# A change to a kernel

A Trainium2 kernel in Tile. Each change is traced through the code before it is run; then its result is given, and at the end why.

## The inputs

From the reference program:

~~~python
D_MODEL = 1024
BATCH = 1
SEQ = 512
DEPTH = 1
CHUNK = 64
EPS = 1e-6
A_HEADS = 8
A_HEAD_DIM = 64
A_WIDTH = A_HEADS * A_HEAD_DIM
A_LEFT_CHUNKS = 8
A_MAX_REL = 128
B_HEADS = 8
B_KEY_DIM = 64
B_VAL_DIM = 64
B_KWIDTH = B_HEADS * B_KEY_DIM
B_VWIDTH = B_HEADS * B_VAL_DIM
C_HEADS = 8
C_Q_RANK = 256
C_KV_RANK = 128
C_NOPE = 64
C_ROPE = 32
C_V = 64
C_WIDTH = C_HEADS * C_V
C_QBLOCK = 128
ROPE_BASE = 10000.0
N_BRANCH = 3
BRANCH_WIDTH = 512
D_FF = 4 * D_MODEL
IN_SPLIT_SIZES = (A_WIDTH, A_WIDTH, A_WIDTH,
                  B_KWIDTH, B_KWIDTH, B_VWIDTH, B_VWIDTH,
                  C_Q_RANK, C_KV_RANK, C_ROPE,
                  N_BRANCH * D_MODEL)
IN_COLS = sum(IN_SPLIT_SIZES)
DEPTH_2 = 2
HEAD_DIM = 64
N_FOX_HEADS = D_MODEL // (2 * HEAD_DIM)
N_RET_HEADS = D_MODEL // (2 * HEAD_DIM)
FOX_WIDTH = N_FOX_HEADS * HEAD_DIM
RET_WIDTH = N_RET_HEADS * HEAD_DIM
MIX_WIDTH = FOX_WIDTH + RET_WIDTH
D_FF_2 = -(-8 * D_MODEL // (3 * 128)) * 128
CONV_WIDTH = 3
def setup_inputs(seed=0):
    out = dict(first_inputs(seed))
    for name, value in second_inputs(seed + 1).items():
        if name != "x":
            out[name + "_2"] = value
    return out
def setup_inputs(seed=0):
    import zlib
    import numpy as np
    out = dict(_drawn_inputs(seed))
    spreads = {}
    factors = {'rel_bias': 8.766,
     'mla_q_norm_g': 7.885,
     'mla_kv_norm_g': 6.112,
     'forget_bias_2': 25.696,
     'conv_b_2': 8.0,
     'ple_norm_w_2': 5.489,
     'hgrn_norm_g': 6.527}
    for name, (base, spread) in spreads.items():
        noise = np.random.default_rng([zlib.crc32(name.encode()), seed]).standard_normal(out[name].shape)
        drawn = base * np.exp(spread * noise) if base else spread * noise
        out[name] = __import__('jax').numpy.asarray(drawn.astype(out[name].dtype))
    for name, factor in factors.items():
        out[name] = (out[name] * factor).astype(out[name].dtype)
    return out
~~~

## The kernel

This version passes the check below. Parts that the changes do not touch are left out, as marked.

~~~python
import numpy as np
import concourse.bacc as _bacc
import concourse.bass as bass
import concourse.tile as _tile
from concourse import mybir
from concourse.bass_utils import run_bass_kernel_spmd as _run
F32 = mybir.dt.float32
F32R = mybir.dt.float32r
BF16 = mybir.dt.bfloat16
I32 = mybir.dt.int32
U8 = mybir.dt.uint8
AF = mybir.ActivationFunctionType
# ... lines 13 to 36 left out
KT = D // 128
NT = S // 128
# ... lines 39 to 50 left out
def _cody():
# ... lines 52 to 54 left out
    for bits in (8, 8, 8):
# ... lines 56 to 58 left out
        parts.append(float(p))
        rest -= p
    parts.append(float(np.float32(rest)))
    return parts
VEC = {}
# ... lines 64 to 85 left out
def _consts():
# ... lines 87 to 93 left out
    for s in (64, 32, 16, 8, 4, 2, 1):
        m = (kk // (2 * s) == qq // (2 * s)) & (kk % (2 * s) < s) & (qq % (2 * s) >= s)
        lev.append(m)
    lev.append(kk == qq)
# ... lines 98 to 112 left out
def host(I):
    A = {n: np.asarray(v) for n, v in I.items()}
    cst, lev, mmla, mcau, dec, rot, invf, sgn = _consts()
    o = {"cst": cst, "lev": lev, "mask": np.concatenate([mmla, mcau], axis=1), "dec": dec, "rot": rot}
# ... lines 117 to 124 left out
    cv = [
# ... lines 126 to 128 left out
    o["vec"] = np.ascontiguousarray(np.concatenate([
# ... lines 130 to 133 left out
        fb[0], fb[1], cv[0], cv[1], invf, sgn], axis=1))
# ... lines 135 to 177 left out
class Eng:
    def __init__(self, net, name, eng):
        self._net, self._name, self._eng = net, name, eng
    def __getattr__(self, op):
        f, net, name = getattr(self._eng, op), self._net, self._name
        def run(*a, **k):
# ... lines 184 to 186 left out
            ops = sum(isinstance(k.get(o), bass.AP) for o in ("scalar", "scale", "bias"))
# ... lines 188 to 205 left out
class Net:
# ... lines 207 to 209 left out
    def __init__(self, tc, I, out, stop=None, dbg=None):
        self.tc, self.nc, self.I, self.out = tc, tc.nc, I, out
# ... lines 212 to 215 left out
        self.busy = {"dv": 0.0, "ac": 0.0, "gp": 0.0}
        self.dv, self.ac, self.pl = Eng(self, "dv", self.nc.vector), Eng(self, "ac", self.nc.scalar), Eng(self, "gp", self.nc.gpsimd)
        self.live = {"g": 0, "tri": 0, "ps": 0, "wh": 0, "wl": 0}
# ... lines 219 to 223 left out
        self.raw, self.wh, self.wl = {}, {}, {}
    def run(self):
        tc = self.tc
        with (
            tc.tile_pool(name="const", bufs=1) as self.cp,
            tc.tile_pool(name="wraw", bufs=3) as self.wr,
            tc.tile_pool(name="wsp", bufs=4) as self.ws,
            tc.tile_pool(name="tri", bufs=self.NTRI) as self.trip,
            tc.tile_pool(name="g", bufs=self.NG) as self.gp,
            tc.tile_pool(name="pad", bufs=2) as self.pad,
            tc.tile_pool(name="sm", bufs=16) as self.sp,
            tc.tile_pool(name="dr", bufs=2, space=bass.MemoryType.DRAM) as self.dp,
            tc.tile_pool(name="ps", bufs=8, space=PSUM) as self.pp,
# ... lines 237 to 242 left out
    def w(self, *engs):
        return max(0.0, max(self.busy[e] for e in engs) - self.now) + self.LAT
    def sig(self, ev, *engs):
        ev.t = self.now + self.w(*engs)
    def spawn(self, gen, prio):
        self.procs.append([prio, gen, self.now])
    def drive(self):
        while self.procs or self.endp is not None:
# ... lines 251 to 289 left out
    def take(self, role, n, cap):
        while self.role.get(role, 0) + n > cap:
            yield lambda: self.role.get(role, 0) + n <= cap
        self.role[role] = self.role.get(role, 0) + n
    def give(self, role, n=1):
        self.role[role] -= n
    def _tile(self, kind, pool, shape, dt, name, margin):
        while self.live[kind] + 1 + margin > self.cap[kind]:
# ... lines 298 to 302 left out
    def g(self, name, dt=F32, margin=0):
        return self._tile("g", self.gp, [128, S], dt, name, margin)
    def tri(self, name, dt=F32):
        return self._tile("tri", self.trip, [128, 1280], dt, name, 0)
    def ps(self, name, margin=0):
        return self._tile("ps", self.pp, [128, S], F32, name, margin)
    def free(self, *ts):
        for t in ts:
            kind, _ = self.tags.pop(id(t))
            self.live[kind] -= 1
# ... lines 313 to 327 left out
        nc, cp, I = self.nc, self.cp, self.I
# ... lines 329 to 338 left out
    def consts2(self):
        nc, I = self.nc, self.I
        self.dv.tensor_copy(self.idb, self.ident)
        mk = yield from self.g("mk")
        self.pl.dma_start(out=mk[:, 0:256], in_=I["mask"])
# ... lines 344 to 355 left out
    def fill(self, upto=None):
        n = len(self.wq)
        while self.wdma < (upto or n) and self.wdma - max(self.wsl, BOOT) < 3:
            ap, cols = self.wq[self.wdma][:2]
            t = self.wr.tile([128, cols], F32, tag="raw", name="raw")
# ... lines 361 to 364 left out
    def whi(self):
# ... lines 366 to 368 left out
        raw = self.raw[j]
# ... lines 370 to 372 left out
        if j >= BOOT:
            self.ac.activation(t, raw, AF.Copy)
# ... lines 375 to 378 left out
    def wlo(self):
        nc, j = self.nc, self.wsl
        cols, m = (self.wq[j] + (0,))[1:3]
        raw = self.raw.pop(j)
# ... lines 383 to 395 left out
    def nextw(self):
        i, n = self.wi, len(self.wq)
        if self.booting:
            self.wi += 1
            return self.wh.pop(i), self.wl.pop(i)
        self.fill()
        while self.wsh < min(n, i + 4):
            self.whi()
            while self.wsl < min(self.wsh - 1, i + 3):
                self.wlo()
        while self.wsl < min(n, i + 3, self.wsh):
            self.wlo()
        self.wi += 1
        return self.wh.pop(i), self.wl.pop(i)
    def psr(self, role, cap, name):
        yield from self.take(role, 1, cap)
# ... lines 412 to 414 left out
    def free(self, *ts):
        for t in ts:
            kind, _ = self.tags.pop(id(t))
            if ":" in kind:
                kind, role = kind.split(":")
                self.give(role)
            self.live[kind] -= 1
# ... lines 422 to 424 left out
    def lin(self, ps, w, off, xs, start=True, stop=True):
# ... lines 426 to 434 left out
    def proj(self, chunks, xs, evac):
# ... lines 436 to 445 left out
        self.tasks.append(run)
    def narrow(self, w, m, xs, evac):
        self.wq.append((w, KT * m, m))
# ... lines 449 to 459 left out
        self.tasks.append(run)
    def group(self, w, cut, xs, evacs, late=1):
# ... lines 462 to 464 left out
        self.wq.append((w[:, :, hi - c:hi].rearrange("g p c -> p g c"), c * n))
        def run():
            x = xs()
            pss = []
            for j in range(n):
                ps = yield from self.psr("lin", max(n, self.lincap), "lin")
                yield from self.lin(ps, self.nextw(), 0, x[:-late], True, False)
                pss.append(ps)
# ... lines 473 to 476 left out
        self.tasks.append(run)
    def multi(self, chunk, parts):
        self.wq.append(chunk)
# ... lines 480 to 485 left out
        self.tasks.append(run)
    def call(self, fn):
# ... lines 488 to 490 left out
        self.tasks.append(run)
    def dve_mul(self, out, ps, rb, c=None):
# ... lines 493 to 496 left out
            self.dv.scalar_tensor_tensor(out=out, in0=ps, scalar=c, in1=rb, op0=ALU.mult, op1=ALU.mult)
    def split(self, src, X_, free=True):
        nc = self.nc
        X_.h = yield from self.g("xh", F32R)
        X_.l = yield from self.g("xl", F32R)
        self.ac.activation(X_.h, src, AF.Copy)
        yield self.w("ac")
        self.dv.tensor_tensor(out=X_.l, in0=src, in1=X_.h.bitcast(F32), op=ALU.subtract)
        if free:
            self.free(src)
        self.sig(X_.ev, "dv")
    def feed(self, N, k, x, gain, done=None):
        nc = self.nc
        X_ = N.xs[k]
        g = self.v(gain, k)
        X_.h = yield from self.g("xh", F32R)
        X_.l = yield from self.g("xl", F32R)
        self.ac.activation(X_.h, x, AF.Copy, scale=g)
        sq = yield from self.g("sq")
        self.ac.activation(sq, x, AF.Square)
        yield self.w("ac")
        self.dv.scalar_tensor_tensor(out=X_.l, in0=x, scalar=g, in1=X_.h.bitcast(F32), op0=ALU.mult, op1=ALU.subtract)
        self.sig(X_.ev, "dv")
        if done:
# ... lines 521 to 526 stand in the diff
        elif N.n < KT:
            self.pl.tensor_tensor(out=N.accs[0], in0=N.accs[0], in1=sq, op=ALU.add)
            self.free(sq)
        else:
# ... lines 531 to 536 stand in the diff
                self.nc.tensor.matmul(ps[:, n * t:n * t + n], a[:, 128 * t:128 * t + 128], rhs,
                                      start=j == 0, stop=j == len(accs) - 1)
                self.now += 20.0
    def rowsum(self, ps, a, n):
        w = a.shape[-1]
        for t in range(w // 128):
            self.tr(ps[:, 128 * t:128 * t + 128], a[:, 128 * t:128 * t + 128])
        yield 300.0
        r = self.sm(w // n, "rs")
        self.dv.tensor_reduce(out=r, in_=ps[:, :w].rearrange("p (t f) -> p t f", f=n), axis=AX.X, op=ALU.add)
        return r
    def powm(self, src, n, scale, eps):
        nc = self.nc
        ms = self.sm(n, "ms")
        self.dv.tensor_scalar(out=ms, in0=src, scalar1=scale, scalar2=eps, op0=ALU.mult, op1=ALU.add)
        yield self.w("dv")
        rt = self.sm(n, "rt")
        self.pl.tensor_tensor(out=rt, in0=ms, in1=self.neg[:, 0:n], op=ALU.pow)
        yield self.w("gp")
        return rt
    def bcast(self, rt, n=NT):
        nc = self.nc
        ps = yield from self.psr("po", 1, "bc")
        for t in range(NT):
# ... lines 561 to 563 left out
        self.ac.activation(rb, ps, AF.Copy)
# ... lines 565 to 567 left out
    def rstd(self, N, n=D, eps=EPS):
        yield N.sqev
        ps = yield from self.psr("po", 1, "cs")
        if len(N.accs) == 1:
            sums = yield from self.rowsum(ps, N.accs[0], 128)
        else:
            self.colsum(ps, N.accs, self.ones[:, 0:1], 1)
            sums = ps[:, 0:NT]
            yield 400.0
        self.free(*N.accs)
# ... lines 578 to 580 left out
        N.rt = yield from ms
        N.tev.t = self.now
        N.rb = yield from self.bcast(N.rt)
        N.ev.t = self.now
    def values(self, chunks, nks, N, vs, centred=False):
# ... lines 586 to 590 left out
        def run():
            yield from self.take("lin", NT, self.lincap)
            pss = []
            for t in range(NT):
                p = yield from self.ps("v")
                self.tags[id(p)] = ("ps:lin", p)
                pss.append(p)
            kk = -1
            for c in range(nch):
                while self.booting and self.wsl <= self.wi:
# ... lines 601 to 616 left out
        self.tasks.append(run)
    def vput(self, ps, N, t, vs, centred):
# ... lines 619 to 622 left out
        if centred:
# ... lines 624 to 626 left out
            self.dv.tensor_reduce(out=mu, in_=ph, axis=AX.X, op=ALU.add)
            self.dv.scalar_tensor_tensor(out=c.rearrange("p (h d) -> p h d", d=HD),
                                           in0=mu.rearrange("p (h o) -> p h o", o=1).to_broadcast([128, H, HD]),
                                           scalar=-1.0 / HD, in1=ph, op0=ALU.mult, op1=ALU.add)
# ... lines 631 to 635 left out
        for e in range(2):
            v = yield from self.g("vs", F32R)
            two.append(v)
            d = v.rearrange("p (h a d) -> p h a d", a=2, d=64)
            self.ac.activation(d[:, :, e], src[:, :, e], AF.Copy, scale=r)
# ... lines 641 to 648 left out
        if vs.n == NT:
            self.sig(vs.ev, "dv")
# ... lines 651 to 654 left out
    def pv(self, h, vs, ph, pl, evs, y, yev):
        nc = self.nc
        po = yield from self.psr("po", 1, "po")
        at = self.AT
        for j in range(NT):
            if evs is not None:
                yield evs[j]
            o = po[:, 128 * j:S]
# ... lines 663 to 666 left out
        self.spawn(self.pvout(h, po, y, yev), 0)
    def pvout(self, h, po, y, yev):
# ... lines 669 to 671 left out
        self.ac.activation(tl[a], po[b], AF.Copy)
        yield self.w("ac")
        self.dv.tensor_tensor(out=y[a], in0=po[a], in1=tl[a], op=ALU.add)
        self.free(po, tl)
        self.sig(yev, "dv")
    def stack(self, q, k):
        qh = yield from self.g("qh", F32R)
        self.ac.activation(qh, q.h, AF.Copy)
        qd, ks, ql = [], [], []
        for e in range(2):
            r, o = slice(64 * e, 64 * e + 64), slice(64 - 64 * e, 128 - 64 * e)
            ks.append((yield from self.g("ks", F32R)))
            self.ac.activation(ks[e][r], k.h[r], AF.Copy)
            ql.append((yield from self.g("ql", F32R)))
            self.pl.memset(ql[e][o].bitcast(F32), 0.0)
        yield self.w("ac")
        for e in range(2):
            r, o = slice(64 * e, 64 * e + 64), slice(64 - 64 * e, 128 - 64 * e)
            self.dv.tensor_tensor(out=ks[e][o], in0=k.h[r], in1=ks[e][r].bitcast(F32), op=ALU.subtract)
            qd.append((yield from self.g("qd", F32R)))
            self.pl.tensor_scalar(out=qd[e][r], in0=qh[r].bitcast(F32), scalar1=1.0, scalar2=1.0, op0=ALU.mult, op1=ALU.mult)
            self.ac.activation(qd[e][o], qh[r].bitcast(F32), AF.Copy)
        for e in range(2):
            r = slice(64 * e, 64 * e + 64)
            self.dv.tensor_tensor(out=ql[e][r], in0=q.h[r], in1=qh[r].bitcast(F32), op=ALU.subtract)
        self.free(qh, q.h, k.h)
        yield self.w("dv", "gp", "ac")
        return [[(qd[e], ks[e]), (ql[e], ks[e])] for e in range(2)], [[qd[0], ks[0], ql[0]], [qd[1], ks[1], ql[1]]]
    def head(self, h, qk, vs, y, yev, bias, mask, qdone, hdone):
        nc = self.nc
        yield from self.take("S", 1, TUNE["S"])
        P = yield from self.tri("P")
        po = (0, 128, 384, 768, 1280)
        pev = [Ev() for _ in range(NT)]
        for i in range(NT):
            w = 128 * (i + 1)
            ps = yield from self.psr("sc", 2, "sc")
            for j, (q, k) in enumerate(qk):
# ... lines 710 to 716 stand in the diff
        yield from self.take("T", 1, TUNE["T"])
        yield vs.ev
        ph = yield from self.tri("ph", F32R)
        pl = yield from self.tri("pl", F32R)
        evs = [Ev() for _ in range(NT)]
        at = self.AT
        yield pev[NT - 1]
        for j in range(NT):
            pt = yield from self.psr("pt", 1, "pt")
            for i in range(j, NT):
                self.tr(pt[:, 128 * (i - j):128 * (i - j) + 128], P[:, po[i] + 128 * j:po[i] + 128 * j + 128])
            self.spawn(self.hilo(pt, ph[:, at[j]:at[j + 1]], pl[:, at[j]:at[j + 1]], evs[j]), 0)
            yield None
        self.free(P)
        yield from self.pv(h, vs, ph, pl, evs, y, yev)
# ... lines 732 to 738 stand in the diff
            lg = yield from self.g("lg")
            src = lg[:, :w]
            self.dv.tensor_tensor_reduce(out=src, in0=ps[:, :w], in1=bias(w), scale=1.0, scalar=3.0e38,
                                           op0=ALU.add, op1=ALU.min, accum_out=m)
            self.free(ps)
            tmp = lg
        else:
            src = ps[:, :w]
            self.dv.tensor_reduce(out=m, in_=src, axis=AX.X, op=ALU.min)
            tmp = ps
        yield self.w("dv")
        sm = self.sm(1, "sum")
        self.ac.activation(p, src, AF.Exp, bias=m, scale=-1.0, accum_out=sm)
        self.free(tmp)
        yield self.w("ac")
# ... lines 754 to 761 stand in the diff
        src = ps[:, :w]
        self.ac.activation(h, src, AF.Copy)
        yield self.w("ac")
        self.dv.tensor_tensor(out=l, in0=src, in1=h.bitcast(F32), op=ALU.subtract)
        self.free(ps)
        self.sig(ev, "dv")
    def build(self):
        I = self.I
        self.lincap = 5
        self.endp = None
        self.N = N = Norm()
        self.spawn(self.load_x(N), 1)
        self.spawn(self.rstd(N), 1)
        self.macc = [None] * KT
        self.gl = {}
        self.mx = [X() for _ in range(KT)]
        ya, yb, yc = ([X() for _ in range(4)] for _ in range(3))
        C = self.branch_c(N, yc)
        self.branch_a(N, ya, C)
        if self.stop == "a":
            return self.dump(ya)
        C.pair(0)
        self.gates(0, TUNE["GA"] + TUNE["GB"], N)
        C.pair(1)
# ... lines 786 to 813 left out
        N2 = Norm()
        self.wout1(N2)
        if self.stop == "mix":
            return self.dump(self.x)
        self.ffn1(N2)
    def dump(self, tiles):
        def run():
            nc = self.nc
            for j, y in enumerate(tiles):
                if isinstance(y, X):
                    yield y.ev
                    t = yield from self.g("d")
                    self.dv.tensor_tensor(out=t, in0=y.h.bitcast(F32), in1=y.l.bitcast(F32), op=ALU.add)
# ... lines 827 to 836 left out
    def load_x(self, N):
# ... lines 838 to 841 left out
        self.ac.activation(self.sm(1, "t"), z[:, 0:1], AF.Copy)
        ps = yield from self.ps("z")
# ... lines 844 to 847 left out
        def x(k):
            t = yield from self.g("xin")
            nc.sync.dma_start(out=t, in_=self.I["xT"][k])
            ts.append(t)
# ... lines 852 to 865 left out
        for k in range(KT):
# ... lines 867 to 870 left out
            self.ac.activation(X_.h, ts[k], AF.Copy, scale=g)
            new = k < BOOT or k % 2
            if new:
                while j > max(2, self.wi + 1):
# ... lines 875 to 878 left out
            sq = yield from self.g("sq")
            self.ac.activation(sq, ts[k], AF.Square)
# ... lines 881 to 885 left out
            self.sig(X_.ev, "dv")
            self.free(ts[k])
            self.sqadd(N, sq)
        self.booting = False
        self.spawn(self.consts2(), 1)
    def qk(self, w, N, out, c=None):
        self.proj([(w, 1024)], lambda: N.xs, self.qkev(N, out, c))
    def qkev(self, N, out, c=None):
        def evac(ps):
# ... lines 895 to 898 left out
            self.sig(out.ev, "dv")
# ... lines 900 to 904 left out
    def heads(self, pr, q, k, vs, y, mk, mask, prio=2):
        for x in q + k:
            yield from self.need(x)
        if mk:
            yield from self.take("Q", 1, TUNE["Q"])
# ... lines 910 to 914 left out
        for e in range(2):
# ... lines 916 to 918 left out
            def qdone(e=e):
                self.free(*used[e])
                if mk and e:
                    self.give("Q")
# ... lines 923 to 926 left out
            self.spawn(self.head(2 * pr + e, qk[e], vs, t, e2[e], fn, mask, qdone, done), prio + pr)
# ... lines 928 to 930 left out
    def branch_a(self, N, ya, C):
        I, nc = self.I, self.nc
# ... lines 933 to 936 left out
        def mk(h):
# ... lines 938 to 940 left out
            yield self.w("gp") + TUNE["SD"]
# ... lines 942 to 953 left out
    def gate(self, n, m, N, out):
        def evac(ps):
# ... lines 956 to 961 left out
            self.sig(out.ev, "ac")
        self.proj([(self.I["w1"][23 + 8 * n + m], 1024)], lambda: N.xs, evac)
    def gates(self, n, upto, N):
        gs = self.gl.setdefault(n, [])
        while len(gs) < upto:
            gs.append(X())
# ... lines 968 to 971 left out
    def up(self, n, m, ys, gs, last=False):
        nc, macc = self.nc, self.macc
        def evac(j):
            def run(ps):
# ... lines 976 to 981 left out
                else:
                    eng = self.dv if last else self.pl
                    eng.tensor_tensor(out=macc[m + j], in0=macc[m + j], in1=g.h, op=ALU.add)
# ... lines 985 to 992 left out
    def wout1(self, N2):
# ... lines 994 to 1000 left out
        def evac(m):
            def run(ps):
                x = self.x[m] = yield from self.g("x")
                yield from self.need(xin[m])
                self.dv.tensor_tensor(out=x, in0=ps, in1=xin[m].h, op=ALU.add)
                self.free(ps, xin[m].h)
                yield self.w("dv")
                yield from self.feed(N2, m, x, "ffn")
# ... lines 1009 to 1015 left out
    def logsig(self, z, f, s, out):
        nc = self.nc
        self.dv.scalar_tensor_tensor(out=out, in0=f, scalar=-1.0, in1=s, op0=ALU.add, op1=ALU.add)
        self.pl.tensor_scalar(out=f, in0=f, scalar1=TINY, scalar2=1.0, op0=ALU.max, op1=ALU.min)
        yield self.w("dv", "gp")
        self.ac.activation(f, f, AF.Ln)
        yield self.w("ac")
        self.dv.tensor_tensor(out=f, in0=f, in1=z, op=ALU.min)
        self.dv.tensor_tensor(out=out, in0=f, in1=out, op=ALU.subtract)
        yield self.w("dv")
    def gnorm(self, o, eps):
        nc = self.nc
        sq = yield from self.g("sq")
        self.ac.activation(sq, o, AF.Square)
        yield self.w("ac")
        ps = yield from self.psr("po", 1, "gs")
        sums = yield from self.rowsum(ps, sq, HD)
        self.free(sq)
# ... lines 1034 to 1038 left out
        self.pl.tensor_scalar(out=ex.rearrange("p (a b) -> p a b", b=64),
                                in0=rt.rearrange("p (a b) -> p a b", b=1).to_broadcast([128, 2 * NT, 64]),
                                scalar1=1.0, scalar2=1.0, op0=ALU.mult, op1=ALU.mult)
        yield self.w("gp")
        pb = yield from self.psr("po", 1, "pb")
# ... lines 1044 to 1049 left out
    def silu(self, z):
# ... lines 1051 to 1053 left out
        self.pl.tensor_tensor(out=z, in0=z, in1=t, op=ALU.mult)
        self.free(t)
        yield self.w("gp")
# ... lines 1057 to 1059 left out
        I = self.I
# ... lines 1061 to 1069 left out
    def hgrn(self, pr, q, z, gz, vs, y):
# ... lines 1071 to 1073 left out
        yield from self.take("B", 1, 2)
# ... lines 1075 to 1081 left out
        self.ac.activation(k, z, AF.Sigmoid, scale=-1.0)
        yield self.w("ac")
        yield from self.logsig(z, f, k, pre)
        self.dv.tensor_tensor(out=suf, in0=pre, in1=z, op=ALU.subtract)
        self.free(f, z)
        yield self.w("dv")
        yield from self.take("Bl", 1, 2)
        dg = []
        for e in range(2):
            d = yield from self.g("dg")
            self.pl.memset(d, 0.0)
            dg.append(d)
# ... lines 1094 to 1098 left out
        self.dv.tensor_tensor(out=t, in0=q, in1=k, op=ALU.mult)
# ... lines 1100 to 1102 left out
        while s < S:
# ... lines 1104 to 1106 left out
            if s == 1:
                t = yield from self.g("t1")
                self.pl.memset(t, 0.0)
                yield self.w("gp")
# ... lines 1111 to 1113 left out
            elif s <= 64:
                yield from self.level(eq, ek, 6 - s.bit_length() + 1, dg)
                if s == 64:
                    yield from self.take("Bt", 1, 1)
                    for e in range(2):
                        hi.append((yield from self.tri("sh", F32R)))
                        lo.append((yield from self.tri("sl", F32R)))
# ... lines 1121 to 1137 left out
            fifo.pop(0)
# ... lines 1139 to 1143 left out
        self.give("Bl")
# ... lines 1145 to 1152 left out
        self.give("Bt")
# ... lines 1154 to 1160 left out
        self.dv.scalar_tensor_tensor(out=gz, in0=yv, scalar=self.v("hg"), in1=gz, op0=ALU.mult, op1=ALU.mult)
        self.dv.tensor_tensor(out=gz, in0=pb, in1=gz, op=ALU.mult)
        self.free(pb, yv)
        self.give("B")
        yield self.w("dv")
        yield from self.split(gz, y)
    def hlev(self, q, pre, suf, fifo):
        nc = self.nc
        s = 1
        while s < S:
            while len(fifo) > 1:
# ... lines 1172 to 1178 left out
            if s < 256:
# ... lines 1180 to 1185 left out
                self.dv.tensor_tensor(out=s4[:, :, 0], in0=s4[:, :, 0], in1=t2, op=ALU.add)
                self.dv.tensor_tensor(out=p4[:, :, 1], in0=p4[:, :, 1], in1=t1, op=ALU.add)
# ... lines 1188 to 1191 left out
            fifo.append((eq, ek, ev))
            yield self.w("dv")
            s *= 2
    def hmul(self, q, eq, ev):
        self.dv.tensor_tensor(out=eq, in0=q, in1=eq, op=ALU.mult)
        self.sig(ev, "dv", "ac")
# ... lines 1198 to 1201 left out
        ps = yield from self.psr("sc", 3, "sc")
# ... lines 1203 to 1209 left out
    def level(self, qt, kt, n, dg):
        nc = self.nc
        pss = []
        for e in range(2):
            pss.append((yield from self.psr("sc", 3, "sc")))
# ... lines 1215 to 1236 left out
    def dsplit(self, dg, hi, lo, cnt, done):
        nc = self.nc
        yield self.w("dv")
        for c in range(2):
            src = dg[:, 256 * c:256 * c + 256].rearrange("p (c j) -> p c j", c=2)
            a, b = (self.blocks(x, 896 * c, 512 - 256 * c, 2, 128) for x in (hi, lo))
            self.ac.activation(a, src, AF.Copy)
# ... lines 1244 to 1247 left out
        if cnt[0] == 3:
            self.sig(done, "dv")
    def rsplit(self, ps, hi, lo, arg, cnt, done):
# ... lines 1251 to 1254 left out
        self.ac.activation(a, src, AF.Copy)
        yield self.w("ac")
        self.dv.tensor_tensor(out=b, in0=src, in1=a.bitcast(F32), op=ALU.subtract)
        self.free(ps)
        cnt[0] += 1
        if cnt[0] == 3:
            self.sig(done, "dv")
    def xadd(self, m, ps, nxt=None):
        self.dv.tensor_tensor(out=self.x[m], in0=ps, in1=self.x[m], op=ALU.add)
# ... lines 1264 to 1267 left out
    def ffn1(self, N2):
        I = self.I
        self.call(lambda: setattr(self, "lincap", 6))
        self.spawn(self.rstd(N2), 1)
        def hid(X_):
            def run(ps):
                nc = self.nc
                t = yield from self.g("h")
                yield N2.ev
                self.dve_mul(t, ps, N2.rb)
# ... lines 1278 to 1282 left out
        N = Norm()
        N1 = Norm()
        for half in range(2):
            hs = [X() for _ in range(16)]
            for m in range(16):
                self.proj([(I["wf1"][16 * half + m], 1024)], lambda: N2.xs, hid(hs[m]))
            if half:
                self.call(lambda: self.nfree(N2))
# ... lines 1291 to 1295 left out
        self.call(lambda: self.free(N2.rb))
# ... lines 1297 to 1304 left out
    def fin1(self, N1, N, m):
        nc, x = self.nc, self.x[m]
        sq = yield from self.g("sq")
        self.ac.activation(sq, x, AF.Square)
        yield self.w("ac")
        self.sqadd(N1, sq)
        self.dv.tensor_scalar(out=x, in0=x, scalar1=self.v("fin1", m), scalar2=None, op0=ALU.mult)
        yield self.w("dv")
        yield from self.feed(N, m, x, "attn0")
    def fin1_chain(self, N1, N):
        nc = self.nc
        rs = []
        for n in (N1, N):
            yield n.sqev
            ps = yield from self.psr("po", 1, "cs")
            sums = yield from self.rowsum(ps, n.accs[0], 128)
            self.free(*n.accs)
# ... lines 1322 to 1325 left out
        self.dv.tensor_tensor(out=ms, in0=sums, in1=r1, op=ALU.mult)
        self.dv.tensor_tensor(out=ms, in0=ms, in1=r1, op=ALU.mult)
        rt = yield from self.powm(ms, NT, 1.0 / D, EPS)
        self.dv.tensor_tensor(out=rt, in0=rt, in1=r1, op=ALU.mult)
        N.rt = rt
        yield self.w("dv")
        N.tev.t = self.now
        N.rb = yield from self.bcast(rt)
        N.ev.t = self.now
# ... lines 1335 to 1346 left out
    def layer(self, i, N):
        I, nc = self.I, self.nc
# ... lines 1349 to 1359 left out
        def mk(h):
# ... lines 1361 to 1363 left out
            yield self.w("gp") + TUNE["SD"]
# ... lines 1365 to 1367 left out
            if pr:
                self.qk(I["w2"][i, pr], N, q, -0.125)
                self.qk(I["w2"][i, 4 + pr], N, k)
            self.spawn(self.heads(pr, [q], [k], vf, yf[pr], mk, self.mcau), 1)
        rot = X()
        self.call(lambda: self.spawn(self.rot_load(rot), 1))
        gz = [X() for _ in range(4)]
        def retqk(pr):
            q, k = X(), X()
            self.rotary(I["w2"][i, 8 + pr], N, q, None, rot)
            self.rotary(I["w2"][i, 12 + pr], N, k, 0.125, rot)
            self.spawn(self.ret(pr, q, k, gz[pr], vr, yr[pr]), 7 + pr)
        for o in TUNE["ORD"].split():
            if o == "V":
                self.values([I["wv2"][i, 1, c] for c in range(4)], 2, N, vr, True)
            elif o[0] == "f":
                foxqk(int(o[1]))
            elif o[0] == "r":
                retqk(int(o[1]))
            else:
                self.qk(I["w2"][i, 16 + int(o[1])], N, gz[int(o[1])])
        self.call(lambda: self.nfree(N))
        if self.stop == f"fox{i}":
            return self.dump(yf)
# ... lines 1392 to 1397 stand in the diff
        self.ple_proj(i, 0, pp)
        for half, ys in ((0, yf), (1, yr)):
            ev = [lambda ps, m=m, half=half: self.wout2(i, m, ps, N2 if half else None) for m in range(KT)]
            g = 5 * half
            if g:
                self.group(I["wo2"][i, 0:g], (512, 1024), lambda ys=ys: ys, ev[0:g])
            for m in range(g, KT):
                self.proj([(I["wo2"][i, m][:, 512 * half:512 * half + 512], 512)], lambda ys=ys: ys, ev[m])
            self.call(lambda ys=ys: [self.free(y.h, y.l) for y in ys])
        self.call(lambda: self.free(N.rb, *rot.h))
        if self.stop == f"m{i}":
            return self.dump(self.x)
        N3 = Norm()
        self.ffn2(i, N2, N3, pp)
        if self.stop == f"f{i}":
            return self.dump(self.x)
        N4 = Norm()
        self.ple(i, N3, pp, N4)
        return N4
    def xout(self, m):
        self.xd[m] = self.dp.tile([128, S], F32, tag=f"xd{m}", name="xd", bufs=1)
        self.nc.sync.dma_start(out=self.xd[m], in_=self.x[m])
        self.free(self.x[m])
        self.x[m] = None
    def xback(self, m):
        def run():
            while self.xd[m] is None:
# ... lines 1425 to 1430 left out
    def wout2(self, i, m, ps, N2):
        if N2 is None:
            yield self.xev[m]
        yield from self.xadd(m, ps, (lambda m: self.feed(N2, m, self.x[m], f"ffn{i}")) if N2 else None)
    def fgate(self, i, ps, N, cum):
        nc = self.nc
        ts = []
        for n in ("z", "f", "s", "cum"):
            ts.append((yield from self.g(n)))
        z, f, s_, c = (t[0:32] for t in ts)
        self.ac.activation(f, ps[32:64], AF.Copy)
        yield self.w("ac")
        self.dv.tensor_tensor(out=z, in0=ps[0:32], in1=f, op=ALU.add)
# ... lines 1444 to 1447 left out
        self.pl.tensor_scalar(out=z, in0=z, scalar1=1.0, scalar2=self.v(f"fb{i}")[0:32], op0=ALU.mult, op1=ALU.add)
        yield self.w("gp")
        self.ac.activation(f, z, AF.Sigmoid)
        self.ac.activation(s_, z, AF.Sigmoid, scale=-1.0)
# ... lines 1452 to 1455 left out
        while s < S:
            p4 = c.rearrange("p (b u s) -> p b u s", u=2, s=s)
            t1 = p4[:, :, 0, s - 1:s].to_broadcast([32, S // (2 * s), s])
            self.pl.tensor_tensor(out=p4[:, :, 1], in0=p4[:, :, 1], in1=t1, op=ALU.add)
            s *= 2
        yield self.w("gp")
        cum.h = self.dp.tile([H, S], F32, tag="cd", name="cd")
        self.pl.dma_start(out=cum.h, in_=c[0:H])
        self.free(ts[3])
        cum.ev.t = self.now + 2500.0
    def rot_load(self, rot):
        ts = []
        for j in range(2):
            t = yield from self.g("rot")
            self.pl.dma_start(out=t, in_=self.I["rot"][j])
            ts.append(t)
        rot.h = ts
        rot.ev.t = self.now + 3000.0
    def rotary(self, w, N, out, c, rot):
        def evac(ps):
# ... lines 1476 to 1488 left out
            yield self.w("dv", "gp")
            self.dv.tensor_tensor(out=a, in0=a, in1=b, op=ALU.add)
            self.free(b)
            out.h = a
            self.sig(out.ev, "dv")
        self.proj([(w, 1024)], lambda: N.xs, evac)
    def ret(self, pr, q, k, gz, vs, y):
# ... lines 1496 to 1499 left out
        yield from self.take("R", 1, TUNE["R"])
        decs = []
        for e in range(2):
            decs.append((yield from self.g("dec")))
            self.pl.dma_start(out=decs[e], in_=self.I["dec"][2 * pr + e])
        there = self.now + self.w("gp") + TUNE["SD"]
        yield from self.take("Q", 1, TUNE["Q"])
# ... lines 1507 to 1510 left out
        for e in range(2):
# ... lines 1512 to 1525 left out
            if e:
                self.give("Q")
# ... lines 1528 to 1532 left out
        self.give("R")
        pb = yield from self.gnorm(yv, GN_EPS)
        self.dv.tensor_tensor(out=yv, in0=yv, in1=pb, op=ALU.mult)
# ... lines 1536 to 1539 left out
        self.dv.tensor_tensor(out=gz, in0=yv, in1=gz, op=ALU.mult)
# ... lines 1541 to 1543 left out
    def decay(self, ps, w, dec, h, l, ev):
# ... lines 1545 to 1547 left out
        self.dv.tensor_tensor(out=t2, in0=ps[:, :w], in1=dec[:, :w], op=ALU.mult)
        self.free(ps)
        yield self.w("dv")
        self.ac.activation(h, t2, AF.Copy)
        yield self.w("ac")
        self.dv.tensor_tensor(out=l, in0=t2, in1=h.bitcast(F32), op=ALU.subtract)
        self.free(t)
        self.sig(ev, "dv")
    def ple_proj(self, i, half, out):
        nc, I = self.nc, self.I
# ... lines 1558 to 1564 left out
            for k in range(2):
                self.spawn(load(k), 1)
        def evac(m):
            def run(ps):
                out[m].h = yield from self.g("pp")
                self.ac.activation(out[m].h, ps, AF.Copy)
                self.free(ps)
                self.sig(out[m].ev, "ac")
            return run
        self.tasks.insert(len(self.tasks) - 5, self._wrap(start))
        m = 4 * half
        self.multi((I["wpp"][i, half], 1024), [(256 * j, lambda: ps2, evac(m + j)) for j in range(4)])
        self.call(lambda: [self.free(x.h, x.l) for x in ps2])
    def _wrap(self, fn):
        def run():
            fn()
            yield None
        return run
    def ffn2(self, i, N, N3, pp):
        I = self.I
        nf = FF2 // 128
        cv = VEC[f"cv{i}"]
        self.call(lambda: setattr(self, "lincap", 6))
        self.spawn(self.rstd(N), 1)
        def conv(m, cx):
            def run(ps):
                nc = self.nc
                ap = self.pad.tile([128, S + 2], F32, tag="pad", name="pad")
                c = yield from self.g("cv")
                self.pl.memset(ap[:, 0:2], 0.0)
                yield N.ev
                self.dve_mul(ap[:, 2:], ps, N.rb)
                self.free(ps)
                wj = [self.vec[:, cv + nf * j + m:cv + nf * j + m + 1] for j in range(4)]
                yield self.w("dv")
                self.ac.activation(c, ap[:, 2:], AF.Identity, scale=wj[2], bias=wj[3])
                yield self.w("ac")
                for j in (1, 0):
                    self.dv.scalar_tensor_tensor(out=c, in0=ap[:, j:j + S], scalar=wj[j], in1=c, op0=ALU.mult, op1=ALU.add)
                yield self.w("dv")
                self.ac.activation(c, c, AF.Gelu)
                cx.h = c
                self.sig(cx.ev, "ac")
            return run
        def gate(cx, X_):
            def run(ps):
                nc = self.nc
                t = yield from self.g("gt")
                yield N.ev
                self.dve_mul(t, ps, N.rb)
                self.free(ps)
                yield cx.ev
                self.dv.tensor_tensor(out=t, in0=t, in1=cx.h, op=ALU.mult)
                self.free(cx.h)
                yield self.w("dv")
                yield from self.split(t, X_)
            return run
        ev = []
        for part, (lo, hi) in enumerate(((0, 16), (16, nf))):
            hs = [X() for _ in range(hi - lo)]
            for m in range(lo, hi):
                cx = X()
                ev += [conv(m, cx), gate(cx, hs[m - lo])]
                if m == 1:
                    self.group(I["wup"][i][0:4], (0, 1024), lambda: N.xs, ev, 2)
                elif m > 1:
# ... lines 1631 to 1642 left out
    def ple(self, i, N, pp, N4):
        nc, I = self.nc, self.I
        self.spawn(self.rstd(N), 1)
        def evac(m):
            def run(ps):
# ... lines 1648 to 1656 left out
                self.dv.tensor_tensor(out=self.x[m], in0=self.x[m], in1=g, op=ALU.add)
# ... lines 1658 to 1661 left out
                else:
                    sq = yield from self.g("sq")
                    self.ac.activation(sq, self.x[m], AF.Square)
# ... lines 1665 to 1667 left out
                    self.sqadd(N4, sq)
                    if m == KT - 3:
                        self.sig(N4.sqev, "gp")
# ... lines 1671 to 1680 left out
    def last(self, chunks, N, pp, N4):
# ... lines 1682 to 1684 left out
        def fin(m, ps, g, sq, c, ev):
# ... lines 1686 to 1693 left out
            self.dv.tensor_tensor(out=x[m][:, cs], in0=x[m][:, cs], in1=g[:, cs], op=ALU.add)
            yield self.w("dv")
            self.ac.activation(sq[:, cs], x[m][:, cs], AF.Square)
            yield self.w("ac")
            yield N4.sqev
            acc = N4.accs[0]
            if m < KT - 1:
                self.pl.tensor_tensor(out=acc[:, cs], in0=acc[:, cs], in1=sq[:, cs], op=ALU.add)
                self.sig(ev, "gp")
                return
            yield ev
            self.dv.tensor_tensor(out=acc[:, cs], in0=acc[:, cs], in1=sq[:, cs], op=ALU.add)
# ... lines 1706 to 1713 left out
            for k in range(KT):
                if c == 0 and k % 2 == 0:
                    outs.append((yield from self.tri("out")))
# ... lines 1717 to 1728 left out
        def run():
            w = [self.nextw(), self.nextw()]
            g, sq = [], []
            for m in (KT - 2, KT - 1):
                g.append((yield from self.g("g")))
                sq.append((yield from self.g("sq")))
                yield from self.need(pp[m])
            yield from self.need(N)
            for c in range(2):
                cs = slice(half * c, half * c + half)
                ev = Ev()
                for j in range(2):
# ... lines 1741 to 1748 left out
                    self.spawn(fin(KT - 2 + j, ps, g[j], sq[j], c, ev), 0)
        self.tasks.append(run)
class BranchC:
    def __init__(self, net, N, yc):
        self.n, self.N, self.yc = net, N, yc
# ... lines 1754 to 1760 left out
        n, I = self.n, self.n.I
# ... lines 1762 to 1768 left out
    def krev(self, ps):
# ... lines 1770 to 1772 left out
        n.ac.activation(t, ps[0:64], AF.Copy)
        yield n.w("ac")
        n.dv.tensor_tensor(out=t, in0=ps[64:128], in1=t, op=ALU.add)
# ... lines 1776 to 1778 left out
        n.sig(o.ev, "dv")
    def tables(self):
        n = self.n
        nc, dv = n.nc, n.dv
        pi = yield from n.g("pi", I32)
        n.pl.dma_start(out=pi, in_=n.I["pos"].partition_broadcast(128))
# ... lines 1785 to 1792 left out
        dv.tensor_scalar(out=Ct, in0=r, scalar1=n.v("invf"), scalar2=None, op0=ALU.mult)
        yield n.w("dv")
        dv.tensor_scalar(out=kq, in0=Ct, scalar1=float(0.5 / np.pi), scalar2=MAGIC, op0=ALU.mult, op1=ALU.add)
        yield n.w("dv")
        dv.tensor_scalar(out=kq, in0=kq, scalar1=MAGIC, scalar2=None, op0=ALU.subtract)
        cur = Ct
        for c in _cody():
            yield n.w("dv")
            dv.scalar_tensor_tensor(out=r, in0=kq, scalar=-c, in1=cur, op0=ALU.mult, op1=ALU.add)
            cur = r
        yield n.w("dv")
        dv.tensor_scalar(out=r, in0=r, scalar1=-PI_LO, scalar2=PI_LO, op0=ALU.max, op1=ALU.min)
        yield n.w("dv")
        n.ac.activation(St, r, AF.Sin)
        dv.scalar_tensor_tensor(out=kq, in0=r, scalar=-1.0, in1=r, op0=ALU.mult, op1=ALU.max)
        yield n.w("ac", "dv")
        dv.tensor_scalar(out=kq, in0=kq, scalar1=-1.0, scalar2=float(np.pi / 2), op0=ALU.mult, op1=ALU.add)
        dv.tensor_scalar(out=St, in0=St, scalar1=n.v("sgn"), scalar2=None, op0=ALU.mult)
# ... lines 1811 to 1814 left out
        n.sig(self.tab.ev, "ac")
    def norm(self, N, lat, gain, width):
        n = self.n
        nc = n.nc
        N.accs = []
        for j, o in enumerate(lat):
# ... lines 1821 to 1824 left out
            sq = yield from n.g("sq")
            n.ac.activation(sq, o.h, AF.Square)
            n.ac.activation(X_.h, o.h, AF.Copy, scale=g)
# ... lines 1828 to 1830 left out
            N.accs.append(sq)
            n.sig(X_.ev, "dv")
        n.sig(N.sqev, "dv")
        yield from n.rstd(N, width)
    def krope(self):
# ... lines 1836 to 1842 left out
        n.dv.tensor_tensor(out=t[64:96], in0=t[64:96], in1=Ct[64:96], op=ALU.mult)
        n.dv.tensor_tensor(out=t[96:128], in0=t[96:128], in1=St[96:128], op=ALU.mult)
        yield n.w("dv")
        n.ac.activation(k[64:96], t[96:128], AF.Copy)
        yield n.w("ac")
        n.dv.tensor_tensor(out=k[64:96], in0=t[64:96], in1=k[64:96], op=ALU.add)
        n.free(t)
        self.kro.h = k
        n.sig(self.kro.ev, "dv")
    def shared(self):
        n, I = self.n, self.n.I
        n.values([I["wcv"]], 1, self.Nk, self.vs)
        def evac(g):
            def run(ps):
# ... lines 1857 to 1869 left out
                yield n.w("dv", "gp")
                n.dv.tensor_tensor(out=t, in0=t, in1=u, op=ALU.add)
                n.free(u)
                self.qr[g].h = t
                n.sig(self.qr[g].ev, "dv")
# ... lines 1875 to 1877 left out
    def pair(self, pr):
        n, I = self.n, self.n.I
        q, k = [X(0), X(0)], [X(0), X(0)]
        def evac(out, N, c):
            def run(ps):
# ... lines 1883 to 1889 left out
                for e in range(2):
                    if out is q:
# ... lines 1892 to 1894 left out
                        n.ac.activation(out[e].h[64:96], x.h[r:r + 32], AF.Copy)
                    else:
                        yield from n.need(self.kro)
                        n.pl.tensor_scalar(out=out[e].h[64:96], in0=self.kro.h[64:96], scalar1=1.0, scalar2=1.0,
                                                op0=ALU.mult, op1=ALU.mult)
                    n.sig(out[e].ev, "dv", "ac" if out is q else "gp")
                if out is q:
                    if pr % 2:
                        n.free(x.h)
                self.left -= 0.5
                if self.left == 0:
                    n.free(self.kro.h, *self.tab.h)
                    n.free(self.Nq.rb, self.Nk.rb)
                    n.nfree(self.Nq)
                    n.nfree(self.Nk)
            return run
        xq, xk = (lambda: self.Nq.xs[0:2]), (lambda: self.Nk.xs[0:1])
        n.multi((I["wcp"][pr], 384), [(0, xq, evac(q, self.Nq, -C_SCALE)), (256, xk, evac(k, self.Nk, None))])
        n.spawn(n.heads(pr, q, k, self.vs, self.yc[pr], None, n.mmla, 6), 1)
class X:
    def __init__(self, s=None):
        self.h = self.l = None
        self.ev = Ev()
        self.s = slice(0, 96) if s == 0 else None
class Norm:
# ... lines 1920 to 1926 stand in the diff
    def __init__(self):
        self.t = [None] * NT
        self.n = 0
        self.left = H
        self.ev = Ev()
_INS = ["cst", "lev", "mask", "dec", "rot", "xT", "pT", "pos", "ext", "vec", "w1", "wv1", "wcp", "wcr", "wcv", "wbr",
        "wo1", "wf1", "wf2", "w2", "w2f", "wfg", "wkr", "wv2", "wo2", "wup", "wdn", "wpg", "wpp"]
def kernel(**inputs):
    o = host(inputs)
    nc = _bacc.Bacc("TRN2", target_bir_lowering=False, num_devices=1)
    ins = {}
    for n in _INS:
        ins[n] = nc.dram_tensor(n, o[n].shape, mybir.dt.from_np(o[n].dtype), kind="ExternalInput").ap()
    out = nc.dram_tensor("out_0_dram", (KT, 128, S), F32, kind="ExternalOutput").ap()
    with _tile.TileContext(nc) as tc:
        Net(tc, ins, out).run()
    r = _run(nc, [{n: o[n] for n in _INS}], core_ids=[0])
    y = np.asarray(r.results[0]["out_0_dram"]).reshape(D, S)
    return np.ascontiguousarray(y.T).reshape(1, S, D)
~~~

## The check

Each version is built for the chip and then run in the instruction-level simulator with its race detector on. The run must end, and the outputs must be finite and agree with the reference within bounds. A version can fail by a data race, a semaphore race, a deadlock, NaN or inf, wrong values, a read of memory that it has not written, or a refusal by the build. The simulator fills memory that was never written with NaN and refuses most reads of bytes that still belong to an earlier tile. Tile gives a tile its slot at its first write; tiles of one tag take their slots in the order in which the code first writes them, while other ready work may be reordered; a deadlock over slots is found when the kernel is built. The race detector takes semaphore waits and drains, with what follows from them, as order. Queue order serves between TensorE's matmuls and transposes, except in the row-tile case below; on another engine it does not order a compute instruction's write after an earlier compute instruction's read, whatever the distance. It also counts as data races, when nothing orders them, two engines on one PSUM bank and 32-partition quadrant, reads included; two matmuls from different row tiles of one tiling mode into one bank and quadrant; and two Pool instructions in which different Q7 cores both read or both write the same 16 partitions, the cores being counted from each operand's start partition. A wait on an engine's compute instruction covers its earlier compute instructions. Most reads of SBUF or PSUM bytes last written under another tensor's name are refused, padding included.

## Change 1, to the kernel above

~~~diff
--- before.py
+++ after.py
@@ -521,6 +521,11 @@
             done()
         self.sqadd(N, sq)
     def sqadd(self, N, sq):
+        if N.defer:
+            N.defer.append(sq)
+            if len(N.defer) == KT + 1:
+                self.spawn(self.sqsum(N), 0)
+            return
         N.n += 1
         if N.n == 1:
             N.accs = [sq]
@@ -531,6 +536,16 @@
             self.dv.tensor_tensor(out=N.accs[0], in0=N.accs[0], in1=sq, op=ALU.add)
             self.free(sq)
             self.sig(N.sqev, "dv")
+    def sqsum(self, N):
+        yield self.w("dv")
+        a = N.defer.pop(1)
+        while len(N.defer) > 1:
+            sq = N.defer.pop(1)
+            self.pl.tensor_tensor(out=a, in0=a, in1=sq, op=ALU.add)
+            self.free(sq)
+            yield self.w("gp")
+        N.accs = [a]
+        self.sig(N.sqev, "gp")
     def colsum(self, ps, accs, rhs, n):
         for t in range(NT):
             for j, a in enumerate(accs):
@@ -710,7 +725,7 @@
                 self.mm(ps[:, :w], q[:, 128 * i:w], k[:, :w], j == 0, mask is None and j == len(qk) - 1)
             if mask is not None:
                 self.mm(ps[:, 128 * i:w], self.idb, mask, False, True)
-            self.spawn(self.soft(ps, w, P[:, po[i]:po[i + 1]], bias, pev[i]), 0)
+            self.spawn(self.soft(ps, w, P[:, po[i]:po[i + 1]], bias, pev[i], bias and mask), 0)
             yield 300.0
         qdone()
         self.give("S")
@@ -732,7 +747,7 @@
         self.free(ph, pl)
         self.give("T")
         hdone()
-    def soft(self, ps, w, p, bias, ev):
+    def soft(self, ps, w, p, bias, ev, mask):
         nc = self.nc
         m = self.sm(1, "m")
         if bias is not None:
@@ -754,8 +769,12 @@
         r = self.sm(1, "r")
         self.dv.reciprocal(r, sm)
         yield self.w("dv")
-        self.pl.tensor_scalar(out=p, in0=p, scalar1=r, scalar2=1.0, op0=ALU.mult, op1=ALU.mult)
-        self.sig(ev, "gp")
+        if mask:
+            self.ac.activation(p, p, AF.Copy, scale=r)
+            self.sig(ev, "ac")
+        else:
+            self.pl.tensor_scalar(out=p, in0=p, scalar1=r, scalar2=1.0, op0=ALU.mult, op1=ALU.mult)
+            self.sig(ev, "gp")
     def hilo(self, ps, h, l, ev, after=None):
         nc = self.nc
         w = h.shape[-1]
@@ -1392,6 +1411,7 @@
         if self.stop == f"ret{i}":
             return self.dump(yr)
         N2 = Norm()
+        N2.defer = [None]
         pp = [X() for _ in range(KT)]
         self.xev = [Ev() for _ in range(KT)]
         self.call(lambda: [self.spawn(self.xback(m)(), 1) for m in range(KT)])
@@ -1920,7 +1940,7 @@
     def __init__(self):
         self.xs = [X() for _ in range(KT)]
         self.n = 0
-        self.accs = None
+        self.accs = self.defer = None
         self.sqev, self.tev, self.ev = Ev(), Ev(), Ev()
         self.rt = self.rb = None
 class Vals:
~~~

### Trace

1. The hunks in order.
 - `sqadd` gains an early path. If `N.defer` is truthy it appends `sq`, spawns `sqsum` when the length is `KT + 1`, and returns. This touches pool `g`.
 - `sqsum` is new: Pool adds over the kept tiles, then `N.accs` and `N.sqev`.
 - `head` passes `bias and mask` to `soft`.
 - `soft` takes a sixth parameter, `mask`.
 - Its last scaling of `p` (part of a `tri` tile) runs on ScalarE when `mask` is truthy, else on Pool as before.
 - `layer` sets `N2.defer = [None]`.
 - `Norm.__init__` sets `defer` to None.

2. Which norms take the new path? `self.accs = self.defer = None` gives every norm a falsy `defer`. Only `N2.defer = [None]` in `layer` is truthy, since a list of one None has length 1. N1, N3, N4, the N made in `ffn1`, the norm of `load_x` and the N2 made in `build` keep the old body; those of BranchC do not call `sqadd`. In `layer`, `wout2(i, m, ps, N2 if half else None)` feeds N2 only in the second half, once for each of the 8 values of m, as D = 1024 gives `KT` = 8.

3. Counts in `sqadd`. The first feed makes the list [None, s0], length 2, and returns. The fifth makes it 6. The eighth makes it 9 = `KT + 1`, and one `sqsum` is spawned. No ninth call comes, so it is spawned once, and the list stays truthy throughout.

4. Counts in `sqsum`. `a = N.defer.pop(1)` takes the first tile and leaves None and 7 tiles. The first trip leaves length 7, a middle trip (the fourth) leaves 4, the seventh leaves 1 and the loop ends. Seven adds plus the initial tile cover all eight squares. Index 1 never takes the None. The sum has the old order, feed by feed; only the last add moves from VectorE to Pool, in float32. The value should agree to rounding.

5. Are the squares written before they are read? In `feed`, `self.ac.activation(sq, x, AF.Square)` is emitted before `self.sqadd(N, sq)`, and `sqsum` emits its reads only after the eighth call. Each square is a whole [128, S] tile, so no byte of it is unwritten. The ACT-to-Pool dependency lies on named tiles and Tile makes the semaphores.

6. The Pool chain: each add reads `a`, which the previous Pool add wrote. The Trainium skill's GPSIMD page warns that consecutive Pool instructions are not a barrier between Q7 cores where one core reads partitions another wrote. Here all operands are full [128, S] tiles starting at partition 0, so core k reads and writes the same 16 partitions in every add. Tile also records the dependency on `a`. Both inputs are in SBUF, which Pool may read. No conflict arises.

7. Who waits for the result? `ffn2` spawns `self.rstd(N)`, whose first line is `yield N.sqev`. The old signal in the VectorE branch is skipped for N2. Does anything else set it? `N.accs = [a]` followed by `self.sig(N.sqev, "gp")` closes that: the list is set before the event gets its time. `len(N.accs) == 1` then holds and `rowsum` reads `a`. `self.free(*N.accs)` releases `a`, which is still registered because the loop freed only the other seven. `N.n` stays 0; no printed reader outside `sqadd` consults it.

8. Can the driver stick on `g` capacity? Formerly about two squares were live; now up to eight are. At the last feed the printed holders are roughly 8 of `x`, 16 of `xh`/`xl`, 8 squares, up to 8 of `yr`, 4 of `pp`, 2 of `rot` and 1 of `rb`: about 47. Conv and gate evacuations waiting for `N.ev` add a few, but by then `yr` goes. `NG` is in lines left out, so this cannot be closed as a number. A cycle needs a holder that waits on space. `sqsum` allocates nothing and needs only the eight feeds; the feeds each need three tiles. The attention phase before it holds the norm's 16 input tiles, value tiles for two branches, stacks, `yf` and `yr`, and `x` is spilled by `xout` for it, which suggests that peak is the larger one. No shortage is shown.

9. Does the freeing order fit Tile slots? Each `self.free(sq)` follows the add that reads `sq` in code, so a later `g` tile's first write stands after the last access of the one released. That gives no backward edge.

10. `bias and mask`: with `bias` None the result is None, so the Pool path remains. With a `bias` function the result is the mask itself. Fox heads pass `mk` and `self.mcau`, so they take ScalarE. The `mk` call of `branch_a` is in lines left out; with no mask it stays on Pool. `if mask:` tests an access pattern's truth value, an ordinary object as far as the lines show. Either branch computes the same product, so a different truth value would change only the engine.

11. The new instruction: `self.ac.activation(p, p, AF.Copy, scale=r)`. Is a [128, 1] pointer scale allowed with Copy? `feed` uses this form, and the Trainium skill's ScalarE page gives scale as an immediate or a per-partition operand, with out = func(scale·in + bias). `r` is written by `self.dv.reciprocal(r, sm)` before, under its own name. `p` is SBUF float32 of the same width: `po` differences are 128, 256, 384 and 512, equal to `w`.

12. Order around it. The earlier ScalarE Exp writes `p`, and the Copy reads it on the same engine; Tile records this RAW. In place, input and output coincide element by element. The transposes in `head` read `P` after `yield pev[NT - 1]`, which now gets its time from `self.sig(ev, "ac")`. That event only orders emission, and could an earlier row i be emitted late? Only the last row's event is awaited, as before. Row 3 is spawned last, but rows run independently; moving the masked rows to ScalarE keeps each row's generator yields the same, and the emission of the scaling still comes after the same `yield self.w("dv")`. A row would have to lag row 3, spawned about 300 or more later, for the transposes to be emitted first. The signal's wait estimate follows the engine used. Nothing printed pushes row 0 behind row 3.

13. `sm` slots: `m`, `sum` and `r` are made at the same points, and the reader of `r` is emitted at the same point, only on another engine. The rotation of 16 is untouched. The only printed call of `soft` passes six arguments.

14. Weighing: counts, events, values and operands all close. What remains is the hidden `g` cap with six more squares live, and a timing shift in the driver. The riskiest new access is the Pool read of squares held across eight feeds; it is closed by `if len(N.defer) == KT + 1:` together with the Square emitted before `sqadd`. The forecast is a pass, with a slot deadlock as the main alternative.

Verdict before the run: it passes the check (chance of passing: 82 in 100).

### Result

The version deadlocked.

~~~text
DeadlockException: Deadlock detected!
Tile pad_11138 (needed by I-11140, InstMemset from kernel.py::184) is waiting for a slot of tag 'pad' (without tag= or offset=, a tile's tag is its name) of pool 'pad' (bufs=2); all of that tag's slots are held by pad_11051, pad_11067.
Tile raw_11177 (needed by I-11178, InstDMACopy from kernel.py::362) is waiting for a slot of tag 'raw' (without tag= or offset=, a tile's tag is its name) of pool 'wraw' (bufs=3); all of that tag's slots are held by raw_11039, raw_11087, raw_11132.
If the tiles on a line above must be live at the same time, raise bufs= for their tag or give some of them another tag.
[cut]
~~~

## Trying a fix

The first line says that the `memset` of pad_11138 finds both `pad` slots held by pad_11051 and pad_11067. In `conv`, `ap` is made and its first two columns written before `yield N.ev`; the code that reads it comes after. `sqsum` starts only at the eighth feed and yields after each of seven Pool adds, so `N.ev` comes later. `group` supplies two convs and the next `proj` a third, whose `memset` now stands before the first two pads' last reads. Behind it on Pool stand work of the norm that those reads need, such as `pow` in `powm`. The raw line, on raw_11177, is likely a consequence; the message is cut. A repair must keep a third pad unwritten until an older pad's last read is emitted. A cap in `conv` does so whatever the delay; moving the `memset` alone would let woken convs interleave.

~~~diff
--- before.py
+++ after.py
@@ -1610,6 +1610,7 @@
             def run(ps):
                 nc = self.nc
+                c = yield from self.g("cv")
+                yield from self.take("pad", 1, 2)
                 ap = self.pad.tile([128, S + 2], F32, tag="pad", name="pad")
-                c = yield from self.g("cv")
                 self.pl.memset(ap[:, 0:2], 0.0)
                 yield N.ev
@@ -1622,4 +1623,5 @@
                 for j in (1, 0):
                     self.dv.scalar_tensor_tensor(out=c, in0=ap[:, j:j + S], scalar=wj[j], in1=c, op0=ALU.mult, op1=ALU.add)
+                self.give("pad")
                 yield self.w("dv")
                 self.ac.activation(c, c, AF.Gelu)
~~~

`take` admits two convs, and `give` follows the two last reads of `ap` in code, so each third `memset` has a released slot before it. Taking `c` first keeps the order of `g` requests, and a conv that holds a pad then waits only for `N.ev` and engine times. The waiting conv keeps its PSUM tile; `lincap` 6 leaves two of eight for the norm. The risks are the unprinted driver and another slot cycle that the late norm sets off. Chance of passing: 81 in 100.

The patched version passed the check.

The run confirms that capping pads in `conv` cures the fault, though the patched version was not run on a chip. It gives up the third pad's early `memset`; swapping `c` ahead was not tested alone. "A repair must keep a third pad unwritten" is too strong: the message also offers "raise bufs=". The "next `proj`" and the Pool order of the norm's work behind that `memset` were guesses: lines 1631 to 1642 and `drive` are left out.

## Why change 1 failed

The rule comes from the stated check: Tile gives a tile its slot at its first write, so a first write placed ahead of the last reads that would free its slot closes a cycle when work that those reads need is held up behind the blocked write. Before the change only timing protected these lines. Squares were added as the feeds came, so `N.ev` likely got its time before a third conv reached its `memset`; no `take` limited the pads. The runs do not separate the delay by `sqsum` from the timing shift by the scaling moved to ScalarE; that `sqsum` was the one that mattered is inferred.

On a chip. The build stops while the instructions are being ordered, so no program exists and nothing reaches a chip.

The trace in hindsight. Step 8 went wrong. It saw that "Conv and gate evacuations waiting for `N.ev` add a few", but counted them only in pool `g`. It assumed that "A cycle needs a holder that waits on space". A holder waiting on an event serves as well, when the work behind that event is held up by the blocked write.

`conv` itself showed this: `ap = self.pad.tile(...)`, the memset, then `yield N.ev`, with `tc.tile_pool(name="pad", bufs=2)` and no `take` to limit it. `lincap` 6 leaves room for three conv and gate pairs, so three convs could start against two slots.

Step 7 checked that `sqev` is set, not how much later; step 14 then named `g` as the deadlock risk. The patched version keeps the late event and limits the pads instead.

To carry over. When a change delays an event, list every process that first writes a tile before waiting on that event and reads it after, and count for each tag how many can start meanwhile against `bufs`.
